# A change to a kernel

A Trainium2 kernel in raw Bass. Each change is traced through the code before it is run; then its result is given, and at the end why.

## The inputs

From the reference program:

~~~python
D_MODEL = 1024
BATCH = 1
SEQ = 512
DEPTH = 1
HEAD_DIM = 64
ATTN_GROUPS = ((128, 1), (512, 4), (2048, 16))
ATTN_HEADS_PER_GROUP = 4
ATTN_HEADS = ATTN_HEADS_PER_GROUP * len(ATTN_GROUPS)
ATTN_WIDTH = ATTN_HEADS * HEAD_DIM
ATTN_OUT_WIDTH = ATTN_HEADS_PER_GROUP * HEAD_DIM
ATTN_BLOCK = 128
ROPE_THETA = 500000.0
ROPE_DIM = HEAD_DIM // 4
RWKV_HEADS = D_MODEL // HEAD_DIM
RWKV_WIDTH = RWKV_HEADS * HEAD_DIM
DECAY_LORA = 64
ICLR_LORA = 64
GATE_LORA = 128
D_FF = 4 * D_MODEL
NORM_EPS = 1e-6
GN_EPS = 64e-5
NEG_INF = -1e30
SPLITS = (ATTN_WIDTH, ATTN_WIDTH, ATTN_WIDTH,
          RWKV_WIDTH, RWKV_WIDTH, RWKV_WIDTH,
          DECAY_LORA, ICLR_LORA, GATE_LORA,
          D_MODEL, D_MODEL)
ATTN_QKV_WIDTH = 3 * ATTN_WIDTH
SHIFT_WIDTH = 3 * RWKV_WIDTH + DECAY_LORA + ICLR_LORA + GATE_LORA
IN_WIDTH = sum(SPLITS)
DEPTH_2 = 2
PLE_DIM = 256
Q_BLOCK = 128
EPS = 1e-6
MLA_HEADS = 8
MLA_Q_RANK = 256
MLA_KV_RANK = 128
MLA_NOPE = 64
MLA_ROPE = 32
def setup_inputs(seed=0):
    out = dict(first_inputs(seed))
    for name, value in second_inputs(seed + 1).items():
        if name != "x":
            out[name + "_2"] = value
    return out
def setup_inputs(seed=0):
    import zlib
    import numpy as np
    out = dict(_drawn_inputs(seed))
    spreads = {}
    factors = {'norm_ffn_pre': 3.283,
     'iclr_a0': 5.085,
     'gn_w': 3.936,
     'gn_b': 5.45,
     'g_q_lora_2': 8.0,
     'g_kv_lora_2': 6.906,
     'g_mla_q_2': 8.0,
     'g_mla_k_2': 8.0,
     'g_diff_q_2': 4.142,
     'g_diff_k_2': 4.327,
     'lam_q1_2': 3.19,
     'lam_q2_2': 8.0,
     'lam_k2_2': 4.911,
     'g_win_q_2': 8.0,
     'g_win_k_2': 8.0,
     'conv_b_2': 4.649,
     'g_ple_in_2': 5.987}
    for name, (base, spread) in spreads.items():
        noise = np.random.default_rng([zlib.crc32(name.encode()), seed]).standard_normal(out[name].shape)
        drawn = base * np.exp(spread * noise) if base else spread * noise
        out[name] = jnp.asarray(drawn.astype(out[name].dtype))
    for name, factor in factors.items():
        out[name] = (out[name] * factor).astype(out[name].dtype)
    return out
~~~

## The kernel

This version passes the check below. Parts that the changes do not touch are left out, as marked.

~~~python
from contextlib import ExitStack
import numpy as np
import concourse.bass as bass
from concourse import mybir
F32 = mybir.dt.float32
F32R = mybir.dt.float32r
I32 = mybir.dt.int32
ALU = mybir.AluOpType
ACT = mybir.ActivationFunctionType
AX = mybir.AxisListType.X
P = 128
T = 512
NQ = T // P
D = 1024
KD = D // P
TILES = 8
# ... lines 17 to 20 left out
AH, HD = 12, 64
# ... lines 22 to 54 left out
def tile_of(name, layer, row, col, rows=P, cols=P, at_row=0, at_col=0):
    return (name, layer, row, rows, col, cols, at_row, at_col)
def weight_plan():
    plan = []
    def mat(tag, name, layer, col, k=KD, row=0):
        for t in range(k):
            plan.append((tag, [tile_of(name, layer, row + t * P, col)]))
    def four(tag, tiles, k=KD, row=0):
        assert len(tiles) == 4
        for t in range(k):
            for name, layer, col in tiles:
                plan.append((tag, [tile_of(name, layer, row + t * P, col)]))
# ... lines 67 to 86 left out
        for part in KRV:
# ... lines 88 to 122 left out
        for half in range(2):
# ... lines 124 to 184 left out
def param_columns():
    at, n = {}, 0
# ... lines 187 to 189 left out
        at[name] = n
        n += cols
    for name, cols in [("g_mix_2", 8), ("g_q_lora_2", 2), ("g_kv_lora_2", 1), ("g_mla_q_2", 1), ("g_mla_k_2", 1),
                       ("g_diff_q_2", 1), ("g_diff_k_2", 1), ("lam_q1_2", 1), ("lam_k1_2", 1), ("lam_q2_2", 1),
                       ("lam_k2_2", 1), ("g_diff_out_2", 1), ("g_win_q_2", 1), ("g_win_k_2", 1), ("win_sink_2", 8),
                       ("g_ffn_2", 8), ("conv_w_2", 66), ("conv_b_2", 22), ("g_ple_2", 8), ("g_ple_in_2", 8)]:
        for l in range(LAYERS):
# ... lines 197 to 205 stand in the diff
    c = np.zeros((P, C_END), np.float32)
    i = np.arange(P)
    row, col = i[:, None], i[None, :]
    c[:, C_IDENT:C_IDENT + P] = row == col
# ... lines 210 to 222 stand in the diff
        elif m % HD < 16:
            c[m - 8, C_PERM1 + m] = 1.0
        if 64 <= m < 80:
            c[m + 16, C_PERM2 + m] = -1.0
        elif 80 <= m < 96:
            c[m - 16, C_PERM2 + m] = 1.0
    f1 = 500000.0 ** (-np.arange(8) * 2.0 / 16)
    f2 = 10000.0 ** (-np.arange(16) / 16.0)
    for m in range(P):
        if m % HD < 16:
            c[m, C_INV] = f1[m % 8]
# ... lines 234 to 240 left out
    for at, d in ((M_MOD4, 4), (M_MOD16, 16)):
        same = (row - col) % d == 0
# ... lines 243 to 245 left out
class Signals:
    def __init__(self, nc, ctx):
        self.nc, self.ctx, self.of = nc, ctx, {}
    def __getitem__(self, name):
        if name not in self.of:
            self.of[name] = self.ctx.enter_context(self.nc.semaphore(name))
        return self.of[name]
class Counts:
    def __init__(self, eng, sem, step):
        self.eng, self.sem, self.last = eng, sem, step
# ... lines 256 to 258 left out
        per = self.turn[1].get(name, 0) if self.turn else 0
        return count + self.turn[0] * per if per else count
    def up(self, name):
        self.raised[name] = self.raised.get(name, 0) + 1
        self.last = name
        return 1
    def own(self):
        return self.value(self.last, self.raised[self.last])
    def due(self, name, n=1):
        self.seen[name] = self.seen.get(name, 0) + n
        return self.value(name, self.seen[name])
# ... lines 270 to 273 left out
        self.counts, self.n, self.per = counts, n, per
# ... lines 275 to 292 left out
class Buffers:
    def __init__(self, nc, ctx, ncols, cols):
        def sb(name, shape, dt=F32):
            return ctx.enter_context(nc.sbuf_tensor(name, shape, dt))
# ... lines 297 to 301 left out
        self.h_hi, self.h_lo = sb("h_hi", [P, KD, T], F32R), sb("h_lo", [P, KD, T], F32R)
        with nc.sbuf_tensor("plain", [P, 2 * KD + 8, T], F32) as plain:
# ... lines 304 to 307 left out
        self.const = sb("const", [P, C_END])
# ... lines 309 to 311 left out
        self.col = sb("col", [P, 192])
        self.posi = sb("posi", [P, NQ], I32)
        self.arena = sb("arena", [P, ARENA * T])
        self.posrow_i = self.arena[:, 44 * T:45 * T].bitcast(I32)
        self.psum = {"a": ctx.enter_context(nc.psum_tensor("psum_a", [P, BANKS, T], F32)),
                     "d": ctx.enter_context(nc.psum_tensor("psum_d", [P, BANKS, T], F32))}
# ... lines 318 to 324 stand in the diff
        self.A_V = ar(12, 6).rearrange("p (q n) -> p q n", q=NQ)
        self.A_O = ar(18, 2)[:, 0:NQ * 256].rearrange("p (q n) -> p q n", q=NQ)
        self.A_S, self.A_E, self.A_P = (ar(a, 5).rearrange("p (s n) -> p s n", s=2) for a in (20, 25, 30))
        self.MASKS = ar(35, width=M_BAND)
        self.A_C, self.A_SN, self.A_T = ar(38), ar(39), art(40, 4)
        self.ADA = ar(43)
        self.ADA_RAW = [ar(4 * i, 4) for i in range(KD - ADA_RING)]
        self.ADA_RAW += [self.plain[:, 4 * i:4 * i + 4].rearrange("p n t -> p (n t)") for i in range(ADA_RING)]
        self.N0 = Norm(self, 18)
        self.R_U = ar(0, width=2 * 513).rearrange("p (s n) -> p s n", s=2)
        self.R_PB = self.arena[:, 1028:1028 + 4 * 129].rearrange("p (c n) -> p c n", c=NQ)
        (self.R_R, self.R_K, self.R_V, self.R_T, self.R_SW, self.R_AA, self.R_CUM, self.R_KK) = (
            ar(4 + n) for n in range(8))
        spare = self.plain[:, 0:6].rearrange("p n t -> p (n t)")
        self.R_AR = [t.rearrange("p (c a t) -> p c a t", c=NQ, a=2) for t in (spare[:, 0:2 * T], ar(12, 2))]
        self.R_BH, self.R_KP, self.R_KH = (ar(14 + n) for n in range(3))
# ... lines 341 to 348 stand in the diff
        self.R_O = self.plain[:, KD:2 * KD]
        self.G_SG = [ar(n) for n in (0, 1, 2, 3, 8, 9, 10, 11)]
        self.G_M = art(30, 8)
        self.Y8, self.N1 = art(12, 8), Norm(self, 20)
        self.F_R, self.F_T = art(0, 4), ar(29)
        self.L_M, self.L_Q, self.L_K = art(0, 8), art(8, 4), art(12, 4)
        self.L_V, self.L_O = (ar(a, 4).rearrange("p (q n) -> p q n", q=NQ) for a in (16, 20))
# ... lines 356 to 359 left out
        self.L_D = ar(32, 4).rearrange("p (q n) -> p q n", q=NQ)
# ... lines 361 to 366 left out
    def ar(self, at, n=1, width=None):
        w = width if width is not None else n * T
        return self.arena[:, at * T:at * T + w]
# ... lines 370 to 372 left out
        at = (self.cols[name] if l is None else self.cols[name, l]) + k
        return self.par[:, at:at + 1]
    def pcs(self, name, n, l=None):
        at = self.cols[name] if l is None else self.cols[name, l]
# ... lines 377 to 384 left out
        self.ring, self.n, self.ps, self.full, self.free = ring, n, ps, full, free
class Pe(Counts):
    def __init__(self, eng, sem, b, plan):
        super().__init__(eng, sem, "pe_step")
        self.b, self.plan, self.at, self.old_block = b, plan, 0, False
        self.opened = {"a": 0, "d": 0}
        self.input = self.output = None
    def tile(self, ring):
        n = self.opened[ring]
        self.opened[ring] += 1
        return Tile(ring, n, self.b.psum[ring][:, n % BANKS], self.sem["full_" + ring], self.sem["free_" + ring])
    def emptied(self, tile):
        return self.value("full_" + tile.ring, tile.n + 1)
    def taken(self, tile):
        return self.value("full_" + tile.ring, tile.n + 1 + BANKS)
# ... lines 400 to 408 left out
        self.at = t + n
# ... lines 410 to 417 left out
def pe_product(pe, dst, tag, hi, lo, k, ready, part=None):
# ... lines 419 to 427 left out
        pe.eng.matmul(dst, wh, lo(t), start=False, stop=False)
        m = pe.eng.matmul(dst, wl, hi(t), start=False, stop=t == k - 1)
    return m
def pe_features(pe, ring, tag, act, k=KD, ready=None):
    tl = pe.tile(ring)
    pe.eng.wait_ge(tl.free, pe.emptied(tl))
    pe_product(pe, tl.ps, tag, *act, k, ready).then_inc(tl.full, pe.up("full_" + ring))
    return tl
def pe_four(pe, ring, tag, act, ready, k=KD):
    tiles = [pe.tile(ring) for _ in range(4)]
    pe.eng.wait_ge(tiles[-1].free, pe.emptied(tiles[-1]))
    for t in range(k):
        pe.eng.wait_ge(pe.sem[ready], pe.due(ready))
        for tl in tiles:
# ... lines 442 to 452 left out
def pe_tokens(pe, ring, tag, n, act, k=KD):
    tiles = [pe.tile(ring) for _ in range(NQ)]
# ... lines 455 to 471 left out
    tl = pe.tile(ring)
# ... lines 473 to 477 left out
    tl = pe.tile("a")
# ... lines 479 to 483 left out
    tl = pe.tile("d")
# ... lines 485 to 503 left out
    tl = pe.tile("a")
# ... lines 505 to 510 left out
    for _ in range(n):
# ... lines 512 to 514 left out
def pe_attention(pe, units, lag=2, extra=None, late=None):
    n_units, turned, tl = len(units), {}, None
    pair = 2 if units[0].ready == "p_ready" else 1
    for s in range(n_units + lag + 1):
# ... lines 519 to 524 left out
        if 0 <= s - lag < n_units and units[s - lag].v:
# ... lines 526 to 529 left out
            blocks = [u.e[:, k * P:(k + 1) * P] for k in range(len(u.v))]
# ... lines 531 to 612 left out
def of(hi, lo, at=0):
    return (lambda t: hi[:, at + t, :]), (lambda t: lo[:, at + t, :])
# ... lines 615 to 619 left out
def pe_ada(pe, q0):
    tl = pe.tile("d")
    pe.eng.wait_ge(tl.free, pe.emptied(tl))
# ... lines 623 to 628 left out
    m.then_inc(tl.full, pe.up("full_d"))
def pe_ada_turn(pe):
    b, tl = pe.b, pe.tile("d")
    pe.eng.wait_ge(pe.sem["ada_rows"], pe.due("ada_rows"))
    pe.eng.wait_ge(tl.free, pe.emptied(tl))
    for i in range(NQ):
        m = pe.eng.transpose(tl.ps[:, i * P:(i + 1) * P], b.ADA[:, i * P:(i + 1) * P], b.ident)
    m.then_inc(tl.full, pe.up("full_d"))
# ... lines 637 to 651 left out
def pe_rwkv_value(pe):
    pe_features(pe, "a", "rkv", of(pe.b.h_hi, pe.b.h_lo))
def pe_rwkv_mean(pe):
    pe.eng.wait_ge(pe.output.free, pe.taken(pe.output))
    pe_plain(pe, "d", pe.b.pair, pe.b.R_Y)
def pe_rwkv_variance(pe):
    pe.eng.wait_ge(pe.sem["yc_sq"], pe.due("yc_sq"))
    pe_plain(pe, "a", pe.b.pair, pe.b.R_SQ)
ROWS = (slice(0, HD), slice(HD, P))
# ... lines 661 to 667 stand in the diff
    def first(self, c):
        pe, b = self.pe, self.b
        if c == 0:
            for tl in self.kept:
                pe.eng.wait_ge(tl.free, pe.taken(tl))
        else:
            pe.eng.wait_ge(self.new.free, pe.taken(self.new))
        self.state = b.R_WU[:, 2 + c % 2]
        tl = pe.tile("a")
        pe.eng.wait_ge(tl.free, pe.emptied(tl))
        if c:
            pe.eng.matmul(tl.ps[:, 0:P], self.AR[:, c, 0], self.state, start=True, stop=False)
        for r, u in self.heads(c):
            m = pe.eng.matmul(tl.ps[:, r], b.R_LM[:, u, 2], b.R_VN[:, c, r], start=c == 0,
                              stop=c == 0 or r is ROWS[1])
        m.then_inc(tl.full, pe.up("full_a"))
        self.w = tl
    def second(self, c):
        pe = self.pe
# ... lines 687 to 694 stand in the diff
        pe, b = self.pe, self.b
        pe.eng.wait_ge(self.u.free, pe.taken(self.u))
        if c < NQ - 1:
            new = self.new = pe.tile("d")
            pe.eng.wait_ge(new.free, pe.emptied(new))
            pe.eng.matmul(new.ps[:, 0:P], b.R_BN[:, c], self.U, start=True, stop=False)
            pe.eng.matmul(new.ps[:, 0:P], b.R_KN[:, c], b.R_VN[:, c], start=False, stop=True)\
                .then_inc(new.full, pe.up("full_d"))
        tl = pe.tile("a")
        pe.eng.wait_ge(tl.free, pe.emptied(tl))
        if c:
            pe.eng.matmul(tl.ps[:, 0:P], self.state, self.AR[:, c, 1], start=True, stop=False)
# ... lines 707 to 709 left out
        m.then_inc(tl.full, pe.up("full_a"))
        pe.output = tl
def pe_rwkv_start(pe, lhsT, rhs):
    tiles = [pe.tile("d") for _ in range(2)]
    pe.eng.wait_ge(tiles[1].free, pe.emptied(tiles[1]))
    for c in range(NQ):
        for tl, r in zip(tiles, ROWS):
            m = pe.eng.matmul(tl.ps[:, c * P:(c + 1) * P], lhsT(r, c), rhs(r, c), start=True, stop=True)
            if c == NQ - 1:
                m.then_inc(tl.full, pe.up("full_d"))
def pe_rwkv_maps(pe, j, chunks):
    b, AR = pe.b, pe.b.R_AR[j % 2]
    for c in chunks:
        tiles = [pe.tile("d") for _ in range(2)]
        pe.eng.wait_ge(tiles[1].free, pe.emptied(tiles[1]))
        for tl, r in zip(tiles, ROWS):
            pe.eng.matmul(tl.ps[:, 0:P], b.R_BH[r, c * P:(c + 1) * P], AR[r, c, 1], start=True, stop=True)
        for tl, r in zip(tiles, ROWS):
            pe.eng.matmul(tl.ps[:, P:3 * P], b.R_KH[r, c * P:(c + 1) * P], AR[r, c], start=True, stop=True)\
                .then_inc(tl.full, pe.up("full_d"))
# ... lines 730 to 766 stand in the diff
            pe_rwkv_receptance(pe)
        if k == 4 and more:
            pe_rwkv_value(pe)
        if k in (2, 4) and not more:
            pe_features(pe, "a", "gate", H)
        if k == 5:
            if j:
                pe_rwkv_mean(pe)
# ... lines 775 to 797 stand in the diff
def pe_head_norms(pe, heads, w, rope=False, gates=0):
    b, N = pe.b, pe.b.NH
    for n in range(len(heads) + 1):
        if n < len(heads):
            _, _, rows = heads[n]
            pe.eng.wait_ge(pe.sem["head_sq"], pe.due("head_sq"))
            pe_sums(pe, N.sq[rows, n % 2], w, b.ones[rows, 0:1] if w == 1 else b.pair[:, 0:P:HD])
# ... lines 805 to 809 left out
    if rope:
        pe.eng.wait_ge(pe.sem["head_normed"], pe.due("head_normed", len(heads)))
        for t, _, rows in heads:
# ... lines 813 to 824 left out
def pe_layer(pe, l):
    b = pe.b
    H = of(b.h_hi, b.h_lo)
# ... lines 828 to 834 left out
    for half in range(2):
# ... lines 836 to 840 left out
        pe.eng.wait_ge(v.free, pe.taken(v))
        pe_attention(pe, units_mla(b, half), LAG_MLA, extra=lambda s: pe_gate(pe, gates_at(s, 16, G_MLA[2] * half)))
# ... lines 843 to 849 left out
    pe.eng.wait_ge(v.free, pe.taken(v))
# ... lines 851 to 857 left out
    pe.eng.wait_ge(v.free, pe.taken(v))
# ... lines 859 to 865 left out
        for _ in range(n):
# ... lines 867 to 873 left out
    def up(n_hidden):
        for n in range(2 * n_hidden):
            pe_features(pe, "a", "gate_up", H)
# ... lines 877 to 885 left out
    at, opened = pe.at, dict(pe.opened)
    with pe.loop(turns, w_ready=24, w_used=24, full_a=16, full_d=16, hid_lo=8):
        for half in range(2):
# ... lines 889 to 891 left out
    last = len(hidden_group(NG2 - 1))
# ... lines 893 to 899 left out
def pe_program(eng, sig, b, plan):
    pe = Pe(eng, sig, b, plan)
    H, O = of(b.h_hi, b.h_lo), of(b.o_hi, b.o_lo)
    pe.eng.wait_ge(pe.sem["c_silu"], pe.due("c_silu"))
    tl = pe.tile("d")
# ... lines 905 to 917 left out
        tl = pe_plain(pe, "d", b.const[:, C_PERM1:C_PERM1 + P], (b.A_Q if n < 6 else b.A_K)[:, n % 6])
# ... lines 919 to 927 left out
    last = pe_attention(pe, units_1(b), extra=ada)
# ... lines 929 to 958 left out
    def up():
        for n in range(4):
            pe_features(pe, "a", "up1", H)
# ... lines 962 to 967 left out
    at, opened = pe.at, dict(pe.opened)
    with pe.loop(turns, w_ready=16, w_used=16, full_a=8, full_d=16, hid_lo=8):
        for half in range(2):
# ... lines 971 to 985 left out
    def bank(self):
        self.n += 1
        return self.b.psum["a"][:, (self.n - 1) % BANKS]
# ... lines 989 to 999 left out
    a.eng.wait_ge(a.sem["full_a"], a.due("full_a"))
    a.eng.activation(a.b.col[:, 176:180], a.bank()[:, 0:NQ], ACT.Sqrt, bias=a.b.eps, scale=1.0 / width)\
        .then_inc(a.sem["free_a"], a.up("free_a"))
    a.eng.wait_ge(a.sem[a.last], a.own())
    a.eng.sem_inc(a.sem["std"], a.up("std"))
def act_norm(a, N, k, src, width, dst=None, bias=None, src_ready=None):
# ... lines 1006 to 1009 left out
def act_scaled(a, N, ts, dst, bias=None):
    for t in ts:
        a.eng.wait_ge(a.sem["scaled"], a.due("scaled"))
        if bias is None:
            a.eng.activation(dst(t), N.tmp[:, t % 4], ACT.Copy).then_inc(a.sem["act_hi"], a.up("act_hi"))
# ... lines 1015 to 1017 left out
def act_rwkv_copy(a, n):
    if n - 1 > 0:
        a.eng.wait_ge(a.sem["shifted"], a.value("shifted", n - 1))
    a.eng.wait_ge(a.sem["full_a"], a.due("full_a"))
    a.eng.wait_ge(a.sem[a.last], a.own())
    a.eng.activation(a.b.R_U[:, n % 2, 1:], a.bank(), ACT.Copy).then_inc(a.sem["free_a"], a.up("free_a"))
    a.eng.wait_ge(a.sem[a.last], a.own())
    a.eng.sem_inc(a.sem["u_ready"], a.up("u_ready"))
def act_rwkv_keys(a, j):
    b, n = a.b, 2 + 3 * j
    a.eng.wait_ge(a.sem["full_a"], a.due("full_a"))
    a.eng.wait_ge(a.sem[a.last], a.own())
    a.eng.activation(b.R_SW, a.bank(), ACT.Sigmoid, bias=b.pc("decay_w0", j))\
        .then_inc(a.sem["free_a"], a.up("free_a"))
    a.eng.wait_ge(a.sem["full_a"], a.due("full_a"))
    a.eng.wait_ge(a.sem[a.last], a.own())
    a.eng.activation(b.R_AA, a.bank(), ACT.Sigmoid, bias=b.pc("iclr_a0", j)).then_inc(a.sem["free_a"], a.up("free_a"))
# ... lines 1035 to 1057 left out
    a.eng.activation(b.R_KK, b.R_K, ACT.Square, scale=b.pc("k_k", j)).then_inc(a.sem["kk_sq"], a.up("kk_sq"))
def act_rwkv_length(a):
    b = a.b
    a.eng.wait_ge(a.sem["full_a"], a.due("full_a"))
    a.eng.wait_ge(a.sem[a.last], a.own())
    a.eng.activation(b.R_SW, a.bank(), ACT.Sqrt).then_inc(a.sem["free_a"], a.up("free_a"))
    a.eng.wait_ge(a.sem[a.last], a.own())
    a.eng.sem_inc(a.sem["kk_std"], a.up("kk_std"))
def act_first_gate(a, dst):
    a.eng.wait_ge(a.sem["full_a"], a.due("full_a"))
    a.eng.wait_ge(a.sem[a.last], a.own())
    a.eng.activation(dst, a.bank(), ACT.Sigmoid).then_inc(a.sem["free_a"], a.up("free_a"))
    a.eng.wait_ge(a.sem[a.last], a.own())
    a.eng.sem_inc(a.sem["gate_ready"], a.up("gate_ready"))
def act_rwkv_chunk(a, dst):
    a.eng.wait_ge(a.sem["full_a"], a.due("full_a"))
    a.eng.wait_ge(a.sem[a.last], a.own())
    a.eng.activation(dst, a.bank()[:, 0:P], ACT.Copy).then_inc(a.sem["free_a"], a.up("free_a"))
def act_rwkv(a, j):
    b = a.b
    W, U, Y = b.R_WU[:, 0], b.R_WU[:, 1], [b.R_Y[:, c * P:(c + 1) * P] for c in range(NQ)]
    more = j + 1 < KD
    a.eng.wait_ge(a.sem["full_a"], a.due("full_a"))
    a.eng.wait_ge(a.sem[a.last], a.own())
    a.eng.activation(b.R_G[j % 3], a.bank(), ACT.Copy).then_inc(a.sem["free_a"], a.up("free_a"))
# ... lines 1083 to 1103 left out
        if k == 3 and more:
            act_rwkv_length(a)
    for dst in (b.R_VN, b.R_BN, b.R_KN):
        a.eng.wait_ge(a.sem["full_a"], a.due("full_a"))
        a.eng.wait_ge(a.sem[a.last], a.own())
        a.eng.activation(dst, a.bank().rearrange("p (c n) -> p c n", c=NQ), ACT.Copy)\
# ... lines 1110 to 1115 stand in the diff
    a.eng.wait_ge(a.sem[a.last], a.own())
    a.eng.activation(a.b.G_SG[n], a.bank(), ACT.Sigmoid).then_inc(a.sem["free_a"], a.up("free_a"))
    a.eng.wait_ge(a.sem[a.last], a.own())
    a.eng.sem_inc(a.sem["late_gate"], a.up("late_gate"))
def act_rwkv_centered(a):
    b = a.b
# ... lines 1122 to 1124 left out
def act_rwkv_deviation(a):
    b = a.b
    a.eng.wait_ge(a.sem["full_a"], a.due("full_a"))
    a.eng.wait_ge(a.sem[a.last], a.own())
    a.eng.activation(b.R_STD, a.bank(), ACT.Sqrt, bias=b.gn_eps, scale=1.0 / HD)\
        .then_inc(a.sem["free_a"], a.up("free_a"))
    a.eng.wait_ge(a.sem[a.last], a.own())
    a.eng.sem_inc(a.sem["gn_std"], a.up("gn_std"))
def act_rwkv_high(a, j):
# ... lines 1134 to 1136 left out
    a.eng.activation(b.o_hi[:, j], b.R_O[:, j], ACT.Copy).then_inc(a.sem["act_hi"], a.up("act_hi"))
def act_rwkv_tail(a):
    b = a.b
    W, U, Y = b.R_WU[:, 0], b.R_WU[:, 1], [b.R_Y[:, c * P:(c + 1) * P] for c in range(NQ)]
# ... lines 1141 to 1153 left out
def act_gate(a, n=1):
    b = a.b
    for _ in range(n):
        if a.gate == 0 and a.counts["merged"] > 0:
            a.eng.wait_ge(a.sem["merged"], a.value("merged", a.counts["merged"]))
        a.eng.wait_ge(a.sem["full_a"], a.due("full_a"))
        a.eng.wait_ge(a.sem[a.last], a.own())
        a.eng.activation(b.L_GATE[a.gate], a.bank(), ACT.Copy).then_inc(a.sem["free_a"], a.up("free_a"))
# ... lines 1162 to 1169 left out
def act_attention(a, units, lag=2, gates=0):
    n_units = len(units)
    for s in range(n_units + lag + 1):
# ... lines 1173 to 1181 left out
        if 0 <= s - lag < n_units and units[s - lag].v:
            u = units[s - lag]
            for b0 in range(0, len(u.v), 4):
                w = min(4, len(u.v) - b0) * P
                a.eng.wait_ge(a.sem["full_a"], a.due("full_a"))
                a.eng.wait_ge(a.sem[a.last], a.own())
                a.eng.activation(u.pt[:, b0 * P:b0 * P + w], a.bank()[:, 0:w], ACT.Copy)\
                    .then_inc(a.sem["free_a"], a.up("free_a"))
def act_head_norms(a, heads, lhs_width, gates=0):
    b, N = a.b, a.b.NH
    base = a.counts.get("head_normed", 0)
    for n in range(len(heads) + 1):
        if n < len(heads):
            t, _, rows = heads[n]
# ... lines 1196 to 1199 left out
        if n:
            _, _, rows = heads[n - 1]
            if base + n - 2 > 0:
                a.eng.wait_ge(a.sem["head_normed"], a.value("head_normed", base + n - 2))
            a.eng.wait_ge(a.sem["full_a"], a.due("full_a"))
            a.eng.wait_ge(a.sem[a.last], a.own())
            w = (1 if lhs_width == MQ else 2) * NQ
            a.eng.activation(N.std[:, (n - 1) % 4 * 8:(n - 1) % 4 * 8 + w], a.bank()[:, 0:w], ACT.Sqrt, bias=b.eps, scale=1.0 / lhs_width)\
                .then_inc(a.sem["free_a"], a.up("free_a"))
# ... lines 1209 to 1211 left out
def act_turned(a, gain=None):
    b = a.b
    for f in range(4):
        a.eng.wait_ge(a.sem["full_a"], a.due("full_a"))
        a.eng.activation(b.L_E[:, f], a.bank(), ACT.Identity, scale=1.0 if gain is None else gain)\
            .then_inc(a.sem["free_a"], a.up("free_a"))
# ... lines 1218 to 1226 left out
        a.eng.wait_ge(a.sem["full_a"], a.due("full_a"))
        a.eng.wait_ge(a.sem[a.last], a.own())
        a.eng.activation(slots[:, n % 2], a.bank(), ACT.Sigmoid).then_inc(a.sem["free_a"], a.up("free_a"))
# ... lines 1230 to 1234 left out
def act_layer(a, l, ins):
    b, N = a.b, a.b.N1
    h, _ = of(b.h_hi, b.h_lo)
    a.eng.wait_ge(a.sem["full_a"], a.due("full_a"))
    a.eng.wait_ge(a.sem[a.last], a.own())
    a.eng.activation(b.col[:, 154:156], a.bank()[:, 0:2], ACT.Exp).then_inc(a.sem["free_a"], a.up("free_a"))
# ... lines 1241 to 1246 left out
        a.eng.wait_ge(a.sem["full_a"], a.due("full_a"))
        a.eng.wait_ge(a.sem[a.last], a.own())
        a.eng.activation(b.L_C[:, n], a.bank(), ACT.Copy).then_inc(a.sem["free_a"], a.up("free_a"))
    a.eng.wait_ge(a.sem["full_a"], a.due("full_a"))
    a.eng.wait_ge(a.sem[a.last], a.own())
    a.eng.activation(b.L_KR, a.bank(), ACT.Copy).then_inc(a.sem["free_a"], a.up("free_a"))
    s_hi, _ = of(b.s_hi, b.s_lo)
    act_norm(a, N, 2, lambda t: b.L_C[:, t], QR, s_hi)
    act_norm(a, N, 1, lambda t: b.L_C[:, 2], KVR, of(b.s_hi, b.s_lo, 2)[0])
    for half in range(2):
        for n in range(4):
            a.eng.wait_ge(a.sem["full_a"], a.due("full_a"))
            a.eng.wait_ge(a.sem[a.last], a.own())
            a.eng.activation(b.L_Q[:, n], a.bank(), ACT.Copy).then_inc(a.sem["free_a"], a.up("free_a"))
            a.eng.wait_ge(a.sem["full_a"], a.due("full_a"))
            a.eng.wait_ge(a.sem[a.last], a.own())
            a.eng.activation(b.L_K[0:NOPE, n], a.bank()[0:NOPE], ACT.Copy).then_inc(a.sem["free_a"], a.up("free_a"))
# ... lines 1264 to 1267 left out
            a.eng.wait_ge(a.sem["full_a"], a.due("full_a"))
            a.eng.wait_ge(a.sem[a.last], a.own())
            a.eng.activation(b.L_V[:, q, half * 256:half * 256 + 256], a.bank()[:, 0:256], ACT.Copy)\
                .then_inc(a.sem["free_a"], a.up("free_a"))
        act_head_norms(a, mla_heads(b, l), MQ, gates=G_MLA[half])
        act_attention(a, columns(units_mla(b, half), b), LAG_MLA, gates=G_MLA[2] * half)
# ... lines 1274 to 1277 left out
    for dst, n in ((b.L_Q, 4), (b.L_K, 4)):
        for t in range(n):
            a.eng.wait_ge(a.sem["full_a"], a.due("full_a"))
            a.eng.wait_ge(a.sem[a.last], a.own())
            a.eng.activation(dst[:, t], a.bank(), ACT.Copy).then_inc(a.sem["free_a"], a.up("free_a"))
    for q in range(NQ):
        a.eng.wait_ge(a.sem["full_a"], a.due("full_a"))
        a.eng.wait_ge(a.sem[a.last], a.own())
        a.eng.activation(b.L_V[:, q], a.bank(), ACT.Copy).then_inc(a.sem["free_a"], a.up("free_a"))
    act_head_norms(a, diff_heads(b, l), HD, gates=G_DIFF[0])
    act_attention(a, columns(units_diff(b, None), b), LAG_DIFF, gates=G_DIFF[1])
# ... lines 1289 to 1298 left out
    for dst, n in ((b.L_Q, 4), (b.L_K, 2)):
        for t in range(n):
            a.eng.wait_ge(a.sem["full_a"], a.due("full_a"))
            a.eng.wait_ge(a.sem[a.last], a.own())
            a.eng.activation(dst[:, t], a.bank(), ACT.Copy).then_inc(a.sem["free_a"], a.up("free_a"))
    for q in range(NQ):
        a.eng.wait_ge(a.sem["full_a"], a.due("full_a"))
        a.eng.wait_ge(a.sem[a.last], a.own())
        a.eng.activation(b.L_V[:, q, 0:P], a.bank()[:, 0:P], ACT.Copy).then_inc(a.sem["free_a"], a.up("free_a"))
    act_head_norms(a, win_heads(b, l), HD, gates=G_WIN[0])
    act_attention(a, columns(units_win(b, l), b), LAG_WIN, gates=G_WIN[1])
# ... lines 1310 to 1324 left out
            a.eng.wait_ge(a.sem["full_a"], a.due("full_a"))
            a.eng.wait_ge(a.sem[a.last], a.own())
            a.eng.activation(b.Y8[:, k], a.bank(), ACT.Copy).then_inc(a.sem["free_a"], a.up("free_a"))
# ... lines 1328 to 1357 left out
def act_program(eng, sig, b, ins):
# ... lines 1359 to 1388 left out
    us = columns(units_1(b), b)
# ... lines 1390 to 1464 left out
class Dve(Counts):
# ... lines 1466 to 1468 left out
    def bank(self):
        self.n += 1
        return self.b.psum["d"][:, (self.n - 1) % BANKS]
    def each(self, mask, n):
        return mask.unsqueeze(1).to_broadcast([P, n, mask.shape[1]])
# ... lines 1474 to 1553 left out
def dve_ada(v, first, last):
# ... lines 1555 to 1557 left out
    if first:
        v.eng.tensor_copy(b.ADA, v.bank()).then_inc(v.sem["free_d"], v.up("free_d"))
    else:
        v.eng.tensor_tensor(b.ADA, b.ADA, v.bank(), ALU.add).then_inc(v.sem["free_d"], v.up("free_d"))
# ... lines 1562 to 1564 left out
def dve_ada_turn(v, r):
    b, n, c0 = v.b, ADA_N // P, v.b.cols["ada_b"]
    v.eng.wait_ge(v.sem["full_d"], v.due("full_d"))
# ... lines 1568 to 1570 left out
    v.eng.tensor_tensor(out, turned, bias, ALU.add).then_inc(v.sem["free_d"], v.up("free_d"))
# ... lines 1572 to 1612 left out
def dve_rwkv_prepare(v, j):
    b, AR, E = v.b, v.b.R_AR[j % 2], v.b.R_E[j % 2]
# ... lines 1615 to 1623 left out
    v.eng.tensor_tensor(b.R_BH, b.R_AA, b.R_CUM, ALU.mult).then_inc(v.sem["dve_step"], v.up("dve_step"))
# ... lines 1625 to 1632 left out
def dve_rwkv_state(v, j, c):
# ... lines 1634 to 1637 left out
    if c:
        v.eng.wait_ge(v.sem[v.last], v.own())
        v.eng.tensor_scalar(pre, old, e, None, ALU.mult).then_inc(v.sem["dve_step"], v.up("dve_step"))
        v.eng.wait_ge(v.sem["full_d"], v.due("full_d"))
# ... lines 1642 to 1645 left out
        v.eng.tensor_tensor(new, own, pre, ALU.add).then_inc(v.sem["free_d"], v.up("free_d"))
    else:
        v.eng.wait_ge(v.sem["full_d"], v.due("full_d"))
        v.eng.wait_ge(v.sem[v.last], v.own())
        v.eng.scalar_tensor_tensor(new, v.bank()[:, 0:P], e, b.pair, ALU.mult, ALU.mult)\
            .then_inc(v.sem["free_d"], v.up("free_d"))
def dve_rwkv_maps(v, chunks):
    b, mask3 = v.b, v.b.const[:, C_MASK4 + P:C_MASK4 + T]
    for c in chunks:
        for u in (c, NQ + c):
            v.eng.wait_ge(v.sem["full_d"], v.due("full_d"))
            v.eng.wait_ge(v.sem[v.last], v.own())
# ... lines 1658 to 1664 stand in the diff
    v.eng.wait_ge(v.sem["full_d"], v.due("full_d"))
    v.eng.wait_ge(v.sem[v.last], v.own())
    v.eng.tensor_tensor(b.x[:, j], v.bank(), b.x[:, j], ALU.mult).then_inc(v.sem["free_d"], v.up("free_d"))
    v.eng.wait_ge(v.sem["full_d"], v.due("full_d"))
# ... lines 1669 to 1703 stand in the diff
            dve_rwkv_normed(v, j - 2)
            dve_rwkv_mixed(v, j - 2)
        if k == 4 and more:
            for step in (4, 8, 9):
                dve_rwkv_input(v, j + 1, step)
        if k == 5:
# ... lines 1710 to 1727 stand in the diff
    b = v.b
    v.eng.wait_ge(v.sem["full_d"], v.due("full_d"))
    v.eng.wait_ge(v.sem[v.last], v.own())
    v.eng.scalar_tensor_tensor(b.R_YC, v.bank(), -1.0 / HD, b.R_Y, ALU.mult, ALU.add)\
        .then_inc(v.sem["free_d"], v.up("free_d"))
# ... lines 1733 to 1755 left out
def dve_attention(v, us, lag=2, extra=None, late=None):
# ... lines 1757 to 1759 left out
    for s in range(len(us) + lag + 1 + late_by):
        if s < len(us):
# ... lines 1762 to 1774 left out
            for m in parts:
                w = m.shape[1]
                v.eng.wait_ge(v.sem["full_d"], v.due("full_d"))
                v.eng.wait_ge(v.sem[v.last], v.own())
                v.eng.tensor_tensor_reduce(out=u.s[:, at:at + w], in0=v.bank()[:, 0:w], in1=m, scale=1.0, scalar=least, op0=ALU.add, op1=ALU.max, accum_out=u.top)\
                    .then_inc(v.sem["free_d"], v.up("free_d"))
# ... lines 1781 to 1800 left out
        if 0 <= s - lag - 1 - late_by < len(us) and us[s - lag - 1 - late_by].v:
            u = us[s - lag - 1 - late_by]
            if u.ready == "p_ready":
                v.eng.wait_ge(v.sem["full_d"], v.due("full_d"))
                v.eng.wait_ge(v.sem[v.last], v.own())
                v.eng.tensor_copy(u.o, v.bank()[:, 0:u.width]).then_inc(v.sem["free_d"], v.up("free_d"))
            else:
# ... lines 1808 to 1812 left out
                v.eng.wait_ge(v.sem["full_d"], v.due("full_d"))
                v.eng.wait_ge(v.sem[v.last], v.own())
                v.eng.tensor_scalar(u.o, v.bank()[:, 0:u.width], u.inv, None, ALU.mult)\
                    .then_inc(v.sem["free_d"], v.up("free_d"))
# ... lines 1817 to 1819 left out
def dve_shift(v, n, dst, mu):
# ... lines 1821 to 1824 left out
    v.eng.tensor_tensor(b.R_T, u[:, 0:T], u[:, 1:T + 1], ALU.subtract).then_inc(v.sem["dve_step"], v.up("dve_step"))
# ... lines 1826 to 1890 left out
def dve_setup(v, step):
# ... lines 1892 to 1908 left out
    inc, strict = b.const[:, C_MASK4 + P:C_MASK4 + 2 * P], b.const[:, C_MASK4:C_MASK4 + P]
# ... lines 1910 to 2052 left out
def dve_program(eng, sig, b):
# ... lines 2054 to 2140 left out
    def low(n):
# ... lines 2142 to 2199 left out
def build(nc, ins, out, plan):
    blocks = len(plan) // TILES
    cols, ncols = param_columns()
    with ExitStack() as ctx:
# ... lines 2204 to 2212 left out
        def _(eng):
# ... lines 2214 to 2241 left out
        def _(eng):
# ... lines 2243 to 2260 left out
        def _(eng):
            pe_program(eng, sig, b, plan)
        @block.scalar
        def _(eng):
            act_program(eng, sig, b, ins)
        @block.vector
        def _(eng):
# ... lines 2268 to 2297 left out
def kernel(**inputs):
# ... lines 2299 to 2302 left out
    const, masks = constants()
# ... lines 2304 to 2323 left out
~~~

## The check

Each version is built for the chip and then run in the instruction-level simulator with its race detector on. The run must end, and the outputs must be finite and agree with the reference within bounds. A version can fail by a data race, a semaphore race, a deadlock, NaN or inf, wrong values, a read of memory that it has not written, or a refusal by the build. The simulator fills memory that was never written with NaN and refuses most reads of bytes that still belong to an earlier tile.

## Change 1, to the kernel above

~~~diff
--- before.py
+++ after.py
@@ -197,9 +197,9 @@
             at[name, l] = n
             n += cols
     return at, n
-C_IDENT, C_ONES, C_PAIR, C_MASK4, C_LOW1, C_LOW1T, C_LEVEL = 0, 128, 256, 384, 896, 1024, 1152
-C_PERM1, C_PERM2 = 1152 + 6 * 128, 1152 + 7 * 128
-C_INV = 1152 + 8 * 128
+C_IDENT, C_ONES, C_PAIR, C_MASK4, C_LOW1, C_LOW1T, C_EYE, C_LEVEL = 0, 128, 256, 384, 896, 960, 1024, 1088
+C_PERM1, C_PERM2 = 1088 + 5 * 64, 1088 + 5 * 64 + 128
+C_INV = 1088 + 5 * 64 + 256
 C_END = C_INV + 8
 M_NEAR, M_MOD4, M_MOD16, M_BAND, M_END = 0, 256, 768, 1280, 1664
 def constants():
@@ -210,13 +210,14 @@
     c[:, C_ONES:C_ONES + P] = 1.0
     c[:, C_PAIR:C_PAIR + P] = row // HD == col // HD
     c[:, C_MASK4:C_MASK4 + 512] = np.concatenate([col > row, col >= row] * 2, 1)
-    low1 = (row // 2 == col // 2) & (row > col)
-    c[:, C_LOW1:C_LOW1 + P] = low1
-    c[:, C_LOW1T:C_LOW1T + P] = low1.T
-    for k in range(1, 7):
+    r, q = row % HD, col[:, 0:HD]
+    c[:, C_LOW1:C_LOW1 + HD] = (r // 2 == q // 2) & (r > q)
+    c[:, C_LOW1T:C_LOW1T + HD] = (r // 2 == q // 2) & (r < q)
+    c[:, C_EYE:C_EYE + HD] = r == q
+    for k in range(1, 6):
         h = 1 << k
-        m = (row // (2 * h) == col // (2 * h)) & (row // h % 2 == 1) & (col // h % 2 == 0)
-        c[:, C_LEVEL + (k - 1) * P:C_LEVEL + k * P] = m
+        m = (r // (2 * h) == q // (2 * h)) & (r // h % 2 == 1) & (q // h % 2 == 0)
+        c[:, C_LEVEL + (k - 1) * HD:C_LEVEL + k * HD] = m
     for m in range(P):
         if m % HD < 8:
             c[m + 8, C_PERM1 + m] = -1.0
@@ -318,7 +319,7 @@
         c = self.const
         self.ident, self.ones = c[:, C_IDENT:C_IDENT + P], c[:, C_ONES:C_ONES + P]
         self.pair = c[:, C_PAIR:C_PAIR + P]
-        self.zero = c[:, C_LOW1 + P - 1:C_LOW1 + P]
+        self.zero = c[:, C_LOW1 + HD - 1:C_LOW1 + HD]
         self.eps, self.gn_eps = c[:, C_INV + 2:C_INV + 3], c[:, C_INV + 3:C_INV + 4]
         ar, art = self.ar, self.art
         self.A_Q, self.A_K = art(0, 6), art(6, 6)
@@ -341,8 +342,9 @@
         self.R_BV, self.R_G = (ar(17), ar(43), self.plain[:, 4]), (ar(40), ar(44), self.plain[:, 5])
         self.R_VN, self.R_BN, self.R_KN = (ar(18 + n).rearrange("p (c n) -> p c n", c=NQ) for n in range(3))
         self.R_LM = ar(21, 8).rearrange("p (u m t) -> p u m t", u=8, m=4)
-        self.R_Z, self.R_TN = (ar(a, 2).rearrange("p (u t) -> p u t", u=8) for a in (29, 31))
-        self.R_TT = [t.rearrange("p (u t) -> p u t", u=8) for t in (spare[:, 2 * T:4 * T], ar(33, 2))]
+        self.R_Z, self.R_TN = (ar(a).rearrange("p (u t) -> p u t", u=8) for a in (29, 30))
+        self.R_TC = [ar(a).rearrange("p (u t) -> p u t", u=8) for a in (31, 32)]
+        self.R_T6 = [ar(a)[0:HD].rearrange("p (u t) -> p u t", u=8) for a in (33, 34)]
         self.R_E = (self.col[:, 156:159], self.col[:, 172:175])
         self.R_WU = ar(35, width=1024).rearrange("p (s n) -> p s n", s=8)
         self.R_Y, self.R_YC, self.R_SQ, self.R_STD = (ar(n) for n in (37, 38, 41, 42))
@@ -661,7 +663,7 @@
 class PeChain:
     def __init__(self, pe, j, kept):
         self.pe, self.b, self.j, self.kept, self.new = pe, pe.b, j, kept, None
-        self.AR, self.TT = self.b.R_AR[j % 2], self.b.R_TT[j % 2]
+        self.AR, self.TC, self.T6 = self.b.R_AR[j % 2], self.b.R_TC[j % 2], self.b.R_T6[j % 2]
         self.W, self.U = self.b.R_WU[:, 0], self.b.R_WU[:, 1]
     def heads(self, c):
         return [(ROWS[i], NQ * i + c) for i in range(2)]
@@ -687,8 +689,12 @@
         pe.eng.wait_ge(self.w.free, pe.taken(self.w))
         tl = pe.tile("a")
         pe.eng.wait_ge(tl.free, pe.emptied(tl))
+        upper, lower = ROWS
         for r, u in self.heads(c):
-            m = pe.eng.matmul(tl.ps[:, r], self.TT[:, u], self.W[:, r], start=True, stop=True)
+            pe.eng.matmul(tl.ps[upper, r], self.TC[upper, u], self.W[upper, r], start=True, stop=True)
+            pe.eng.matmul(tl.ps[lower, r], self.TC[lower, u], self.W[lower, r], start=True, stop=False)
+        for r, u in self.heads(c):
+            m = pe.eng.matmul(tl.ps[lower, r], self.T6[:, u], self.W[upper, r], start=False, stop=True)
         m.then_inc(tl.full, pe.up("full_a"))
         self.u = tl
     def third(self, c):
@@ -730,37 +736,50 @@
     return tiles[1]
 def pe_rwkv(pe, j, chain):
     b = pe.b
-    H, AR, TT, LT = of(b.h_hi, b.h_lo), b.R_AR[j % 2], b.R_TT[j % 2], b.R_LM[:, :, 0]
+    H, AR, TC, LT = of(b.h_hi, b.h_lo), b.R_AR[j % 2], b.R_TC[j % 2], b.R_LM[:, :, 0]
     more = j + 1 < KD
     pe_features(pe, "a", "g2", of(b.s_hi, b.s_lo, 1), 1)
     pe_features(pe, "a", "gate", H)
     pe_features(pe, "d", "branch", of(b.s_hi, b.s_lo, 2), 2)
     pe.eng.wait_ge(pe.sem["rk_ready"], pe.due("rk_ready"))
     pe_plain(pe, "d", b.pair, b.R_T)
-    low = lambda r, c: b.R_BH[r, c * P:(c + 1) * P]
-    pe_rwkv_start(pe, low, lambda r, c: AR[r, c, 0])
-    pe_rwkv_start(pe, lambda r, c: AR[r, c, 0], low)
+    pe_rwkv_start(pe, lambda r, c: b.R_BH[r, c * P:(c + 1) * P], lambda r, c: AR[r, c, 0])
+    tl = pe.tile("d")
+    pe.eng.wait_ge(tl.free, pe.emptied(tl))
+    for c in range(NQ):
+        for half in ROWS:
+            at = slice(c * P + half.start, c * P + half.stop)
+            for i, r in enumerate(ROWS):
+                u = NQ * i + c
+                m = pe.eng.matmul(tl.ps[half, u * HD:(u + 1) * HD], AR[r, c, 0, half], b.R_BH[r, at],
+                                  start=True, stop=True)
+    m.then_inc(tl.full, pe.up("full_d"))
     if more:
         pe_rwkv_keys(pe, j + 1)
     else:
         pe_features(pe, "a", "gate", H)
-    def four(g, lhsT, rhs):
+    def blocks(lhsT, rhs):
         tl = pe.tile("d")
         pe.eng.wait_ge(tl.free, pe.emptied(tl))
-        for i in range(4):
-            u = 4 * g + i
-            m = pe.eng.matmul(tl.ps[:, i * P:(i + 1) * P], lhsT[:, u], rhs[:, u], start=True, stop=True)
+        for u in range(8):
+            for r in ROWS:
+                m = pe.eng.matmul(tl.ps[r, u * HD:(u + 1) * HD], lhsT(r, u), rhs[r, u], start=True, stop=True)
         m.then_inc(tl.full, pe.up("full_d"))
         return tl
-    for k in range(1, 7):
+    def corner(out, lhsT, rhs):
+        tl = pe.tile("a")
+        pe.eng.wait_ge(tl.free, pe.emptied(tl))
+        for u in range(8):
+            m = pe.eng.matmul(tl.ps[out, u * HD:(u + 1) * HD], lhsT(u), rhs(u), start=True, stop=True)
+        m.then_inc(tl.full, pe.up("full_a"))
+        return tl
+    for k in range(1, 6):
         c = k - 1 if chain and k <= NQ else None
-        z = []
-        for g in range(2):
-            if k == 1:
-                pe.eng.wait_ge(pe.sem["t_ready"], pe.due("t_ready"))
-            else:
-                pe.eng.wait_ge(normal[g].free, pe.taken(normal[g]))
-            z.append(four(g, LT, b.R_TN))
+        if k == 1:
+            pe.eng.wait_ge(pe.sem["t_ready"], pe.due("t_ready"))
+        else:
+            pe.eng.wait_ge(normal.free, pe.taken(normal))
+        z = blocks(lambda r, u: LT[r, u, r], b.R_TN)
         if c is not None:
             chain.first(c)
         if k == 2 and more:
@@ -775,23 +794,24 @@
             for src in (b.R_V, b.R_BH, b.R_KH):
                 turned = pe_turned(pe, [src[:, q * P:(q + 1) * P] for q in range(NQ)])
             pe_rwkv_maps(pe, j, (0, 1))
-        if k == 6:
-            maps = pe_rwkv_maps(pe, j, (2, 3))
         if k == 1:
-            pe.eng.wait_ge(pe.sem["t_ready"], pe.due("t_ready", 2))
-        normal = []
-        for g in range(2):
-            pe.eng.wait_ge(z[g].free, pe.taken(z[g]))
-            if k < 6:
-                normal.append(four(g, TT, b.R_Z))
+            pe.eng.wait_ge(pe.sem["t_ready"], pe.due("t_ready"))
+        pe.eng.wait_ge(z.free, pe.taken(z))
+        normal = blocks(lambda r, u: TC[r, u], b.R_Z)
         if c is not None:
             chain.second(c)
-        for g in range(2):
-            last = four(g, b.R_Z, TT)
+        last = blocks(lambda r, u: b.R_Z[r, u], TC)
         if c is not None:
             chain.third(c)
         if k == 3 and more:
             pe_rwkv_length(pe)
+    upper, lower = ROWS
+    pe.eng.wait_ge(normal.free, pe.taken(normal))
+    z = corner(lower, lambda u: LT[upper, u, lower], lambda u: b.R_TN[upper, u])
+    maps = pe_rwkv_maps(pe, j, (2, 3))
+    pe.eng.wait_ge(last.free, pe.taken(last))
+    pe.eng.wait_ge(z.free, pe.taken(z))
+    last = corner(upper, lambda u: b.R_Z[lower, u], lambda u: TC[lower, u])
     if j:
         pe_rwkv_variance(pe)
     return PeChain(pe, j, (turned, maps, last))
@@ -1110,6 +1130,12 @@
             .then_inc(a.sem["free_a"], a.up("free_a"))
     if j:
         act_rwkv_centered(a)
+    for part, dst in ((slice(HD, P), b.R_Z[HD:P]), (slice(0, HD), b.R_T6[j % 2])):
+        a.eng.wait_ge(a.sem["full_a"], a.due("full_a"))
+        a.eng.wait_ge(a.sem[a.last], a.own())
+        a.eng.activation(dst, a.bank()[part].rearrange("p (u t) -> p u t", u=8), ACT.Copy)\
+            .then_inc(a.sem["free_a"], a.up("free_a"))
+    if j:
         act_rwkv_deviation(a)
 def act_late_gate(a, n):
     a.eng.wait_ge(a.sem["full_a"], a.due("full_a"))
@@ -1658,7 +1684,7 @@
             v.eng.tensor_tensor(b.R_LM[:, u, 1:].rearrange("p m t -> p (m t)"), v.bank()[:, 0:3 * P], mask3, ALU.mult)\
                 .then_inc(v.sem["free_d"], v.up("free_d"))
 def dve_rwkv(v, j):
-    b, TT = v.b, v.b.R_TT[j % 2]
+    b, TC = v.b, v.b.R_TC[j % 2]
     more = j + 1 < KD
     dve_rwkv_prepare(v, j)
     v.eng.wait_ge(v.sem["gate_ready"], v.due("gate_ready"))
@@ -1669,35 +1695,28 @@
     v.eng.wait_ge(v.sem[v.last], v.own())
     v.eng.tensor_tensor(b.R_BV[j % 3], v.bank(), b.R_V, ALU.mult).then_inc(v.sem["free_d"], v.up("free_d"))
     strict = b.const[:, C_MASK4:C_MASK4 + P]
-    low1, low1t = b.const[:, C_LOW1:C_LOW1 + P], b.const[:, C_LOW1T:C_LOW1T + P]
-    eye = v.each(b.ident, 4)
-    four = lambda ps: ps.rearrange("p (u t) -> p u t", u=4)
-    halves = (slice(0, 4), slice(4, 8))
-    for us in halves:
+    low1, low1t, eye = (v.each(b.const[:, at:at + HD], 8) for at in (C_LOW1, C_LOW1T, C_EYE))
+    eight = lambda ps: ps.rearrange("p (u t) -> p u t", u=8)
+    for us in (slice(0, 4), slice(4, 8)):
         v.eng.wait_ge(v.sem["full_d"], v.due("full_d"))
         v.eng.wait_ge(v.sem[v.last], v.own())
-        v.eng.tensor_tensor(b.R_LM[:, us, 0], four(v.bank()), v.each(strict, 4), ALU.mult)\
+        v.eng.tensor_tensor(b.R_LM[:, us, 0], v.bank().rearrange("p (u t) -> p u t", u=4), v.each(strict, 4), ALU.mult)\
             .then_inc(v.sem["free_d"], v.up("free_d"))
-    for us in halves:
+    v.eng.wait_ge(v.sem["full_d"], v.due("full_d"))
+    v.eng.wait_ge(v.sem[v.last], v.own())
+    v.eng.tensor_tensor(b.R_TN, eight(v.bank()), low1, ALU.mult).then_inc(v.sem["free_d"], v.up("free_d"))
+    v.eng.wait_ge(v.sem[v.last], v.own())
+    v.eng.tensor_tensor(b.R_TN, b.R_TN, eye, ALU.add).then_inc(v.sem["t_ready"], v.up("t_ready"))
+    for r in ROWS:
+        v.eng.wait_ge(v.sem[v.last], v.own())
+        v.eng.tensor_tensor(TC[r], b.R_LM[r, :, 0, r], low1t[r], ALU.mult).then_inc(v.sem["dve_step"], v.up("dve_step"))
+    v.eng.wait_ge(v.sem[v.last], v.own())
+    v.eng.tensor_tensor(TC, TC, eye, ALU.add).then_inc(v.sem["t_ready"], v.up("t_ready"))
+    for k in range(1, 6):
+        level = v.each(b.const[:, C_LEVEL + (k - 1) * HD:C_LEVEL + k * HD], 8)
         v.eng.wait_ge(v.sem["full_d"], v.due("full_d"))
         v.eng.wait_ge(v.sem[v.last], v.own())
-        v.eng.tensor_tensor(b.R_TN[:, us], four(v.bank()), v.each(low1, 4), ALU.mult)\
-            .then_inc(v.sem["free_d"], v.up("free_d"))
-        v.eng.wait_ge(v.sem[v.last], v.own())
-        v.eng.tensor_tensor(b.R_TN[:, us], b.R_TN[:, us], eye, ALU.add).then_inc(v.sem["t_ready"], v.up("t_ready"))
-    for us in halves:
-        v.eng.wait_ge(v.sem[v.last], v.own())
-        v.eng.tensor_tensor(TT[:, us], b.R_LM[:, us, 0], v.each(low1t, 4), ALU.mult)\
-            .then_inc(v.sem["dve_step"], v.up("dve_step"))
-        v.eng.wait_ge(v.sem[v.last], v.own())
-        v.eng.tensor_tensor(TT[:, us], TT[:, us], eye, ALU.add).then_inc(v.sem["t_ready"], v.up("t_ready"))
-    for k in range(1, 7):
-        level = b.const[:, C_LEVEL + (k - 1) * P:C_LEVEL + k * P]
-        for us in halves:
-            v.eng.wait_ge(v.sem["full_d"], v.due("full_d"))
-            v.eng.wait_ge(v.sem[v.last], v.own())
-            v.eng.tensor_tensor(b.R_Z[:, us], four(v.bank()), v.each(level, 4), ALU.mult)\
-                .then_inc(v.sem["free_d"], v.up("free_d"))
+        v.eng.tensor_tensor(b.R_Z, eight(v.bank()), level, ALU.mult).then_inc(v.sem["free_d"], v.up("free_d"))
         if k == 2 and more:
             dve_rwkv_input(v, j + 1, 2)
         if k == 2 and j >= 2:
@@ -1710,18 +1729,15 @@
             if j:
                 dve_rwkv_centered(v)
             dve_rwkv_maps(v, (0, 1))
-        if k == 6:
-            dve_rwkv_maps(v, (2, 3))
-        for dst in ((b.R_TN, TT) if k < 6 else (TT,)):
-            for us in halves:
-                v.eng.wait_ge(v.sem["full_d"], v.due("full_d"))
-                v.eng.wait_ge(v.sem[v.last], v.own())
-                v.eng.tensor_tensor(dst[:, us], dst[:, us], four(v.bank()), ALU.add)\
-                    .then_inc(v.sem["free_d"], v.up("free_d"))
+        for dst in (b.R_TN, TC):
+            v.eng.wait_ge(v.sem["full_d"], v.due("full_d"))
+            v.eng.wait_ge(v.sem[v.last], v.own())
+            v.eng.tensor_tensor(dst, dst, eight(v.bank()), ALU.add).then_inc(v.sem["free_d"], v.up("free_d"))
         if j and k < NQ:
             dve_rwkv_state(v, j - 1, k - 1)
         if k in (1, 3) and more:
             dve_rwkv_input(v, j + 1, k)
+    dve_rwkv_maps(v, (2, 3))
     if more:
         dve_rwkv_input(v, j + 1, 7)
 def dve_rwkv_centered(v):
~~~

### Trace

1. Hunks in order.
 - Constants: 64-wide LOW1, LOW1T, a new EYE and five LEVEL masks. PERM1 moves to 1408, PERM2 to 1536, INV to 1664.
 - `zero` moves to column `C_LOW1 + HD - 1`.
 - Buffers: R_Z at arena slot 29, R_TN at 30, R_TC at 31 and 32, R_T6 on partitions 0..63 of 33 and 34.
 - PeChain: `second` uses half-height products into one "a" bank, plus an accumulating T6 product.
 - pe_rwkv: the second start product becomes one "d" bank with 64-wide blocks; the levels use one bank instead of two; the sixth level becomes two `corner` tiles on ring "a".
 - act_rwkv: two copies, from the corner banks to R_Z[64:128] and R_T6.
 - dve_rwkv: whole-bank operations, two `t_ready` raises, five levels, maps (2,3) after the loop.

2. Constants. 1088 + 5*64 = 1408, then 1536 and 1664, with no overlap. EYE covers 1024..1087 and LEVEL starts at 1088. Does `zero` still hold zeros? Column 63 has q = 63, and `r > q` with r at most 63 is never true. It closes there.

3. Buffers. R_LM fills slots 21..28. R_Z at 29 has 512 columns as 8 x 64. TN is 30, TC 31/32, T6 33/34 and R_WU starts at 35, so nothing overlaps inside this phase. G_M covers 30..37 and is used later; the lines ordering its writes after the tail chain's reads of slots 32 and 34 are left out, so that place stays open.

4. First DVE waits against PE "d" tiles. PE opens two tiles in `pe_rwkv_start`, then one for the 64-wide blocks. DVE takes two banks into R_LM[:, us, 0], then one into R_TN. Counts agree. `t_ready` is raised after TN+eye and after TC+eye; PE waits with `due` 1 before `blocks(LT, TN)` at k = 1 and 1 more before using TC. Every DVE operation waits on `v.own()`, so the first raise also covers R_LM. The inputs `b.R_LM[r, :, 0, r]` and `low1t[r]` start on the same partition, so the quadrant rule holds.

5. Levels. At k = 1, PE opens z, normal, last; DVE consumes Z, TN, TC. At k = 2, z waits `normal.free`, so TN is updated. Does `normal` at k = 2 see the updated TC? It waits `z.free`; DVE raises that after its Z operation, which follows the TC add with an own wait. At k = 5 the "d" order is z, mean if j, maps (0,1), normal, last, maps (2,3). DVE goes Z, centered, maps (0,1), TN, TC, maps (2,3). The orders match.

6. Corner. `z = corner(lower, LT[upper,u,lower], TN[upper,u])` has K = 64 on partitions 0..63 and output partitions 64..127, after `normal.free`. ACT copies `a.bank()[64:128]` to `R_Z[64:128]`. Can that overwrite R_Z while k = 5's `last` product reads it? ACT waits `full_a`, raised by a later PE matmul; the TensorE page states that matmuls start and complete in program order, so the reads are over. The second corner waits `last.free` and `z.free`, then writes partitions 0..63, which ACT copies to R_T6. The "a" ring order is turned x3, corner, corner, variance; ACT runs the three copies, centered, the two copies, deviation. No cycle appears: `act_rwkv_centered` needs mean results that precede the corners.

7. Lifetime of T6. Written at j into slot j%2, it is read by the chain during j+1 and rewritten only at j+2. `kept` contains the last corner tile, and `first(0)` waits `tl.free` for it. All 64 partitions and 8 units are written before that read.

8. The 64-wide start block: for one `half`, `for i, r in enumerate(ROWS)` issues a product from rows 0..63 and then one from rows 64..127, both into `tl.ps[half, ...]` of one bank. These are different row tiles into one bank x quadrant. The Trainium skill's PSUM page says software must keep such writes apart, and that they can raise a collision on the chip. `pe_rwkv_start` instead gives each of ROWS its own tile. Whether the simulator flags two writes on the one TensorE queue is not shown; this is a possible B.

9. `PeChain.second`, c = 0, on one bank. `heads(0)` gives (cols 0..63, u = 0) and (cols 64..127, u = 4). Issue order:
 - a: upper, cols 0..63, start=True.
 - b: lower, cols 0..63, TC[lower,0], start=True, stop=False.
 - c: upper, cols 64..127, start=True.
 - d: lower, cols 64..127, TC[lower,4], start=True, stop=False.
 - e: lower, cols 0..63, T6[:,0], start=False.
 - f: lower, cols 64..127, T6[:,4], start=False.

10. What do the written bits hold at e? The PSUM page states that a first matmul clears bits over the whole 2 KiB bank in each quadrant it writes, not just its own columns. After b, lower quadrants 2 and 3 have bits set on 0..63. Matmul d begins in the same bank and quadrants, so it clears those bits and sets only 64..127. Matmul e then meets clear bits on 0..63 and overwrites: the value from b is lost. Matmul f meets set bits and adds correctly. Do a and c matter? They touch quadrants 0 and 1 only and are complete after one matmul, so clearing there loses nothing.

11. Consequence. For head 0 of every pair, lower rows of U become T6^T W[upper] alone, missing TC^T W[lower], which includes the identity part. The same order runs at c = 1, 2 and 3. U feeds the state through `matmul(new.ps[:, 0:P], b.R_BN[:, c], self.U, ...)`, and `third` consumes it next. The values are finite, and half the tokens of each chunk lose their own W term in half the heads. The later group normalisation rescales outputs, so it offers no reason for the error to shrink.

12. Could `first` be the same pattern in a safe form? For c > 0 it opens once across all 128 columns, then adds with start=False. For c = 0 each column group has start=True with no later addition. So `second` alone leaves two open groups in one bank x quadrant.

13. Weighing. Step 10 is certain on every schedule, because PE order is fixed; it raises no error and shows up only in the comparison. The row-tile sharing of step 8 is a possible earlier refusal as a bank conflict, if it is modelled for one engine. Synchronisation, coverage and space close on the printed lines except the G_M reuse. The forecast is wrong values from `start=True` at d clearing b's group before e.

Verdict before the run: it gives wrong values (chance of passing: 4 in 100).

### Result

The version failed with a data race.

~~~text
PsumBankConflict: PSUM bank conflict (core 0): PE WRITE(psum_d) and the earlier PE WRITE(psum_d) both use PSUM bank 5, partitions 0-31, and nothing orders them: the earlier instruction is PE instruction #1050 and engine PE is only synchronized with PE instructions through #1040. PSUM collision: two Tensor Engine matmuls from different row tiles (stationary operands at SBUF partitions 0 and 64, tiling mode 64x64) write the same PSUM bank quadrant (partitions 0-63 and 0-63) without ordering. The PE array runs different row tiles of one tiling mode concurrently; on trn2 this is NRT error 1004 (PSUM_COLLISION) at 4 or more fp32 columns per matmul and silently wrong sums at 1-2 columns.
Prior Instruction I-1526 :  PE Matmult wait:S[free_d]>=94 out=[dt.float32@psum_d_set+512:[[2048, 64], [1, 64]]] in=[dt.float32@arena_set+7168:[[23040, 64], [1, 64]], dt.float32@plain_set:[[12288, 64], [1, 64]]] start_tensor_calc=True stop_tensor_calc=True tile_size=(64, 64) tile_position=(0, 0) 
Current Instruction I-1527 :  PE Matmult out=[dt.float32@psum_d_set+768:[[2048, 64], [1, 64]]] in=[dt.float32@arena_set+1481728:[[23040, 64], [1, 64]], dt.float32@plain_set+786432:[[12288, 64], [1, 64]]] start_tensor_calc=True stop_tensor_calc=True tile_size=(64, 64) tile_position=(64, 0) 
~~~

## Trying a fix

Step 8 found it: I-1526 and I-1527 write psum_d bank 5 from row tiles 0 and 64. `second` repeats it: T6 products follow TC[lower] ones. Both need a completion wait between row tiles; `second` also needs step 10's second opening removed. Waiting preserves the one-bank layout.

~~~diff
--- before.py
+++ after.py
@@ -693,5 +693,7 @@
         for r, u in self.heads(c):
             pe.eng.matmul(tl.ps[upper, r], self.TC[upper, u], self.W[upper, r], start=True, stop=True)
-            pe.eng.matmul(tl.ps[lower, r], self.TC[lower, u], self.W[lower, r], start=True, stop=False)
+            m = pe.eng.matmul(tl.ps[lower, r], self.TC[lower, u], self.W[lower, r], start=r is upper, stop=False)
+        m.then_inc(pe.sem["pe_step"], pe.up("pe_step"))
+        pe.eng.wait_ge(pe.sem["pe_step"], pe.own())
         for r, u in self.heads(c):
             m = pe.eng.matmul(tl.ps[lower, r], self.T6[:, u], self.W[upper, r], start=False, stop=True)
@@ -747,8 +749,11 @@
     tl = pe.tile("d")
     pe.eng.wait_ge(tl.free, pe.emptied(tl))
-    for c in range(NQ):
-        for half in ROWS:
-            at = slice(c * P + half.start, c * P + half.stop)
-            for i, r in enumerate(ROWS):
+    for i, r in enumerate(ROWS):
+        if i:
+            m.then_inc(pe.sem["pe_step"], pe.up("pe_step"))
+            pe.eng.wait_ge(pe.sem["pe_step"], pe.own())
+        for c in range(NQ):
+            for half in ROWS:
+                at = slice(c * P + half.start, c * P + half.stop)
                 u = NQ * i + c
                 m = pe.eng.matmul(tl.ps[half, u * HD:(u + 1) * HD], AR[r, c, 0, half], b.R_BH[r, at],
~~~

Each wait follows completion of every product from the previous row tile in the shared bank, with no ring count changed. In `second`, the first lower product clears both quadrants, the next overwrites its untouched columns, and both T6 products accumulate. A self-wait that counts only earlier products cannot be circular. The risks are the new `pe_step` semaphore and a fault the early stop hid, such as reuse of arena slots. A pass is likelier than not. Chance of passing: 77 in 100.

The patched version stopped with an error in the simulator.

~~~text
RuntimeError: I-2107: start=False matmul into psum_a outside an open accumulation group in that PSUM bank (none started, already stopped, or the data belongs to another group): missing start=True?
~~~

### A second try, on top of the first

The first try's cause held: the run is past I-1527's conflict. Its patch fell short in `second`. I-2107 is a `start=False` write into psum_a outside an open group. The likely match is the T6 product of the second head: it is `start=False`, and the first head's T6 product, issued before it, has `stop=True` in the same bank and quadrants. The simulator therefore refuses this product, although by the written bits it would add. Each head needs its own opening, kept uninterrupted until its T6 product stops it. A wait must separate TC[lower] from T6, and another must separate the first head's T6 from the next head's TC[lower]. The next opening then clears only bits of a finished sum. Reordering here supplies all of that without another bank.

~~~diff
--- before.py
+++ after.py
@@ -691,10 +691,12 @@
         pe.eng.wait_ge(tl.free, pe.emptied(tl))
         upper, lower = ROWS
-        for r, u in self.heads(c):
+        for i, (r, u) in enumerate(self.heads(c)):
+            if i:
+                m.then_inc(pe.sem["pe_step"], pe.up("pe_step"))
+                pe.eng.wait_ge(pe.sem["pe_step"], pe.own())
             pe.eng.matmul(tl.ps[upper, r], self.TC[upper, u], self.W[upper, r], start=True, stop=True)
-            m = pe.eng.matmul(tl.ps[lower, r], self.TC[lower, u], self.W[lower, r], start=r is upper, stop=False)
-        m.then_inc(pe.sem["pe_step"], pe.up("pe_step"))
-        pe.eng.wait_ge(pe.sem["pe_step"], pe.own())
-        for r, u in self.heads(c):
+            pe.eng.matmul(tl.ps[lower, r], self.TC[lower, u], self.W[lower, r], start=True, stop=False)\
+                .then_inc(pe.sem["pe_step"], pe.up("pe_step"))
+            pe.eng.wait_ge(pe.sem["pe_step"], pe.own())
             m = pe.eng.matmul(tl.ps[lower, r], self.T6[:, u], self.W[upper, r], start=False, stop=True)
         m.then_inc(tl.full, pe.up("full_a"))
~~~

Each lower sum now opens, waits, accumulates over exactly the same output and stops before the other head starts. Every switch of row tile within the lower quadrants has a completion wait. Clearing by the second opening leaves the first head's finished data intact. Ring counts stay unchanged and each self-wait counts only earlier products. The remaining risk is a fault after I-2107, notably in the tail chain's arena reuse or numerical bounds. Chance of passing: 83 in 100.

The patched version passed the check.

The pass confirms that completion waits between row tiles and one uninterrupted group per head satisfy the check; the patched version was not run on a chip. It cures both faults and keeps the one-bank layout. "Both need a completion wait" is too strong: the start block could use a bank per row tile. "Also needs step 10's second opening removed" is false: the patched version keeps it, after the first group's stop. "Each head needs its own opening" is too strong as well: by the PSUM page the first try's second lower product finds clear bits on its columns and overwrites, and both T6 products then add. The simulator's refusal is answered here by each T6 product adding to a group that is still open; the waits and the end of the untimely clearing are what a chip needs.

## Why change 1 failed

The deciding rule stands in the Trainium skill's PSUM page: different row tiles must not write one bank quadrant without ordering, and TensorE queue order is not enough. Before the change, `pe_rwkv_start` gave each row tile its own bank and the TT products ran at full height. A chip is harmed too: the page measures error 1004 at 4 or more fp32 columns. A second rule: a new opening there must not precede an open sum's last addition.

The trace in hindsight. Step 8 quoted the exact pair, then left it as "a possible B" because "Whether the simulator flags two writes on the one TensorE queue is not shown". Step 13 ranked it below wrong values. The check fails a version for a data race, the PSUM page gives the measured collision, and no wait stands between the two products.

Steps 9 to 12 describe a second fault that the PSUM page supports: d's `start=True` clears the bits of b's open group. Its numerical effect was not run. They missed that e, with stationary `self.T6[:, u]` on rows 0-63, follows d from rows 64-127 into the same lower quadrants: another row-tile conflict. Step 13 says that the clearing "raises no error and shows up only in the comparison". That holds for a chip, but I-2107's message shows that the simulator checks whose group a `start=False` product adds to, so for the check the claim was unsupported.

Step 13's claim that synchronisation closes on the printed lines is therefore false.

To carry over. When matmuls are split into operands of less than full height that share a PSUM bank, list for each the stationary operand's start partition and the output's quadrants. Two different row tiles of one tiling mode in one bank quadrant with no ordering between them are a conflict, even on disjoint columns and one TensorE queue. Finish each accumulating sum there before another `start=True` opens in the same bank quadrant.
